# A change to a kernel

A Trainium2 kernel in raw Bass. Each change is traced through the code before it is run; then its result is given, and at the end why.

## The inputs

From the reference program:

~~~python
D_MODEL = 2048
BATCH = 1
SEQ = 256
DEPTH = 1
DIFF_HEADS = 8
DIFF_D = 64
NSA_HEADS = 8
NSA_KV = 2
NSA_GROUP = NSA_HEADS // NSA_KV
NSA_DK = 128
NSA_DV = 128
CMP_LEN = 32
CMP_STRIDE = 16
CMP_HIDDEN = 256
SLC_LEN = 64
SLC_TOPK = 16
WINDOW = 512
N_BUCKETS = 32
MAX_DISTANCE = 128
D_FF = 5632
CONV_W = 3
Q_BLOCK = 128
EPS = 1e-6
NEG = -1e30
FORCE = 1e30
TINY = 1e-30
DIFF_QK = DIFF_HEADS * 2 * DIFF_D
DIFF_V = DIFF_HEADS * 2 * DIFF_D
NSA_Q = NSA_HEADS * NSA_DK
NSA_K = NSA_KV * NSA_DK
NSA_V = NSA_KV * NSA_DV
N_GATES = NSA_HEADS * 3
SPLIT_SIZES = (DIFF_QK, DIFF_QK, DIFF_V, NSA_Q, NSA_K, NSA_V, NSA_K, NSA_V, NSA_K, NSA_V, N_GATES)
IN_COLS = 2 * DIFF_QK + DIFF_V + NSA_Q + 3 * (NSA_K + NSA_V) + N_GATES
MIX_WIDTH = DIFF_HEADS * 2 * DIFF_D + NSA_HEADS * NSA_DV
ATTN_WIDTH = D_MODEL // 2
HEAD_DIM = 64
N_Q_HEADS = ATTN_WIDTH // HEAD_DIM
N_KV_HEADS = 2
GROUP = N_Q_HEADS // N_KV_HEADS
KV_WIDTH = N_KV_HEADS * HEAD_DIM
WINDOW_2 = 128
BLOCK = 128
def setup_inputs(seed=0):
    out = dict(first_inputs(seed))
    for name, value in second_inputs(seed + 1).items():
        if name != "x":
            out[name + "_2"] = value
    return out
def setup_inputs(seed=0):
    import zlib
    import numpy as np
    out = dict(_drawn_inputs(seed))
    spreads = {}
    factors = {'lambda_q2': 8.0,
     'cmp_pos_k': 8.0,
     'conv_b': 5.884,
     'rnn_lb_logits_2': 8.0,
     'rnn_norm_gain_2': 3.908}
    for name, (base, spread) in spreads.items():
        noise = np.random.default_rng([zlib.crc32(name.encode()), seed]).standard_normal(out[name].shape)
        drawn = base * np.exp(spread * noise) if base else spread * noise
        out[name] = __import__('jax').numpy.asarray(drawn.astype(out[name].dtype))
    for name, factor in factors.items():
        out[name] = (out[name] * factor).astype(out[name].dtype)
    return out
~~~

## The kernel

This version passes the check below. Parts that the changes do not touch are left out, as marked.

~~~python
import math
import numpy as np
import concourse.bass as bass
from concourse import mybir
from contextlib import ExitStack
F32 = mybir.dt.float32
F32R = mybir.dt.float32r
I32 = mybir.dt.int32
ALU = mybir.AluOpType
ACT = mybir.ActivationFunctionType
AX = mybir.AxisListType
P = 128
D = 2048
S = 256
TT = S // P
KC = D // P
# ... lines 17 to 43 left out
NW = 512
TC = TILE // NW
FW = 256
FC = TILE // FW
FT = 2 * KC // FC
# ... lines 49 to 86 left out
LAST = slice(3 * NW, 4 * NW)
LAST_BANK = {"out1": 6, "down1b": 6, "out2": 2, "down2b": 6}
TURN_BANK = {"n2": (2, 3, 4, 5, 6, 7, 2, 3), "n3": (2, 3, 4, 5, 6, 7, 2, 3), "n4": (4, 5, 6, 7, 2, 3, 4, 5)}
FIRST = {"up1a": 4, "in2": 5, "up2a": 4}
def in1_block(n):
    k = max(k for k in range(len(IN1_BLOCKS)) if IN1_FIRST[k] <= n)
    return k, n - IN1_FIRST[k]
def out1_tile(n):
    m = n - IN1_TILES
    if m < 16:
        return [(0, q) for q in range(6)][m] if m < 6 else [(1, q) for q in range(6)][m - 6] if m < 12 else ((m - 12) // 2, 6 + m % 2)
    return m // 8, m % 8
OUT1_END = {109: 0, 111: 1, 119: 2}
def in2_block(n):
    k = max(k for k in range(len(IN2_BLOCKS)) if IN2_FIRST[k] <= n)
    return k, n - IN2_FIRST[k]
class Gemm:
    def __init__(self, kind, first, blocks, tiles, acc=0, turned=0):
        self.kind, self.first, self.blocks, self.tiles, self.acc = kind, first, blocks, tiles, acc
        self.turned = turned
def plan():
    out, n, acc, up = {}, 0, 0, 0
    order = [("in1", "mixed", 12, 8), ("out1", "tok", 4, 8),
             ("up1a", "feat", 12, FT), ("down1a", "tok", 4, 12), ("up1b", "feat", 10, FT), ("down1b", "tok", 4, 10),
             ("in2", "mixed", 11, 8), ("out2", "tok", 4, 8),
             ("up2a", "feat", 8, FT), ("down2a", "tok", 4, 16), ("up2b", "feat", 8, FT), ("down2b", "tok", 4, 16)]
    for name, kind, blocks, tiles in order:
        out[name] = Gemm(kind, n, blocks, tiles, up if kind == "feat" else acc, int(name in ("up1b", "down1b", "up2b", "down2b")))
        assert n % STAGES == 0
        n += blocks * tiles
        if kind == "tok":
            acc += blocks + int(name in NORMED)
        if kind == "feat":
            up += blocks
    return out
def buckets(d):
    half = NB_BUCKETS // 2
    if d < half:
        return d
    return min(half + int(math.log(d / half) / math.log(128 / half) * half), NB_BUCKETS - 1)
def shape_constants():
    i = np.arange(P)
    c = {}
    c["ident"] = np.eye(P, dtype=np.float32)
    onehot = np.zeros((NB_BUCKETS, SK), np.float32)
    for m in range(S):
        onehot[buckets(S - 1 - m), m] = 1.0
    c["onehot"] = onehot
    far = np.full((P, SK), 1e34, np.float32)
    for q in range(P):
        for lo, hi, off in ((0, 128, 0), (128, 256, 256), (256, 384, 256)):
            for col in range(lo, hi):
                d = off + q - col if lo != 0 else q - col
                if 0 <= d < P:
                    far[q, col] = d
    c["far"] = far
    ends = np.zeros((P, TT, NC), np.float32)
    for t in range(TT):
        for n in range(NC):
            ends[:, t, n] = (n * CMP_STRIDE + CMP_LEN - 1 <= t * P + i)
    c["cmp_keep"] = ends
    c["stack"] = np.tile(np.eye(32, dtype=np.float32), (4, 1))
    c["cmp_drop"] = ((1.0 - ends) * NEG).astype(np.float32)
    keep = np.zeros((P, 6, NARROW), np.float32)
    u, t = i[:, None] % NARROW, np.arange(NARROW)[None, :]
    keep[:, 0, :] = u == t
    for n, ln in enumerate(LEVELS[:5]):
        keep[:, n + 1, :] = (u // (2 * ln) == t // (2 * ln)) & (u % (2 * ln) < ln) & (t % (2 * ln) >= ln)
    c["keep"] = keep
    return c
def layout(a):
    return a
def build(nc, w, out, scratch, roots):
    G = plan()
    ctx = ExitStack()
    sems = {}
    def ev(name):
        if name not in sems:
            sems[name] = ctx.enter_context(nc.semaphore(name))
        return sems[name]
# ... lines 167 to 172 stand in the diff
        stage = sb("stage", [P, STAGES, TILE])
        whi = sb("whi", [P, SPLITS, TILE], F32R)
        wlo = sb("wlo", [P, SPLITS, TILE], F32R)
        x = sb("x", [P, TT, D])
        ident = sb("ident", [P, P])
        grow = sb("grow", [P, D])
        posT = sb("posT", [P, 2, CMP_LEN])
        small = sb("small", [P, 24])
        hstat = sb("hstat", [P, 3, 16])
        lbs = sb("lbs", [P, 48])
        half = sb("half", [P, 1])
        parts = sb("parts", [P, TT, 8])
        root_row = sb("root_row", [P, S])
        mixer1 = ExitStack()
        vc4 = sb("vc4", [P, NKV, P], F32, mixer1)
        ones = sb("ones", [P, P], F32, mixer1)
        gates = sb("gates", [P, TT, GATES], F32, mixer1)
        act1 = sb("act1", [P, KC, 2 * S], F32R, mixer1)
        DQK = sb("DQK", [P, 2, HD, S], F32, mixer1)
        NQ = sb("NQ", [P, HN, S], F32, mixer1)
        KCV = sb("KCV", [P, 4, S], F32, mixer1)
        KSW = sb("KSW", [P, 4, S], F32, mixer1)
        DV = sb("DV", [P, TT, 1024], F32, mixer1)
        VS = sb("VS", [P, TT, 256], F32, mixer1)
        VWG = sb("VWG", [P, TT, 256 + GATES], F32, mixer1)
        branch_out = sb("branch_out", [P, HN, S], F32, mixer1)
        bias = sb("bias", [P, 16, S], F32, mixer1)
        work = sb("work", [P, 7 * SK], F32, mixer1)
        pcs = sb("pcs", [P, TT, HN, 32], F32, mixer1)
        keepc = sb("keepc", [P, 2, TT, NC], F32, mixer1)
        cst = sb("cst", [P, 3, TT, HN], F32, mixer1)
        kcT = sb("kcT", [P, 32], F32, mixer1)
        hid = sb("hid", [P, 2, 2, 32], F32, mixer1)
        stack = sb("stack", [P, 32], F32, mixer1)
        mixer1.close()
        scores = work[:, 0:2 * SK].rearrange("p (m k) -> p m k", m=2)
        probs = work[:, 2 * SK:3 * SK]
        probsT = work[:, 3 * SK:7 * SK].rearrange("p (a k) -> p a k", a=4)
        vecs = DV[:, 0, 0:6 * P].rearrange("p (r j) -> p r j", r=6)
        lamv = work[:, 0:256].rearrange("p (a c) -> p a c", a=4)
        tab = work[0:NB_BUCKETS, 512:528]
        hot = work[0:NB_BUCKETS, 1024:1024 + SK]
        urow = work[0:16, 2048:2048 + SK]
        blocks = grow[:, :].rearrange("p (v l g c) -> p v l g c", v=2, l=CMP_LEN, g=NKV)
        cmpw = DQK[:, :, :, :].rearrange("p a c s -> p (a c s)").rearrange("p (r n) -> p r n", r=4)
        part = KCV[:, 0:2, :]
        w2 = KCV[:, 2:4, :].rearrange("p v (a n) -> p v a n", a=2)
        pcT = KCV[:, 0:2, :]
        logitsT = KCV[:, 0:2, :].rearrange("p k (t q) -> p k t q", t=TT)
        squares = KSW[:, 0, :]
# ... lines 223 to 229 stand in the diff
        IR = sb("IR", [P, TT, 1024], F32, mixer2)
        GR = sb("GR", [P, TT, 1024], F32, mixer2)
        attT = sb("attT", [P, HR * TT, P], F32, mixer2)
        sig_g = sb("sig_g", [P, TT, NW], F32, mixer2)
        sinks = sb("sinks", [P, 2, HA], F32, mixer2)
        mixer2.close()
        QAT = win[:, 0:2048].rearrange("p (c s) -> p c s", c=8)
        KD = win[:, 2048:2560].rearrange("p (v s) -> p v s", v=NKV)
        kdup = win[:, 2560:3072].rearrange("p (t v u d) -> p t v u d", t=TT, v=NKV, u=2)
        KV = win[:, 3072:3584].rearrange("p (t n) -> p t n", t=TT)
        far = win[:, 4096:4096 + SK]
        scores2 = win[:, 4480:4480 + 2 * SK].rearrange("p (a k) -> p a k", a=2)
        probsT2 = win[:, 5248:5248 + 2 * SK].rearrange("p (a k) -> p a k", a=2)
        key = win[:, 0:2048].rearrange("p (h s) -> p h s", h=HR)
        spans = win[:, 2048:4096]
        attC = win[:, 4096:4608].rearrange("p (r t) -> p r t", t=NARROW)
        qd2 = win[:, 5120:9216].rearrange("p (a h s) -> p a h s", a=2, h=HR)
        qd, QRT = qd2[:, 0, :, :], qd2[:, 1, :, :]
        o_rows = win[:, 2048:4096].rearrange("p (r j) -> p r j", j=P)
        crossT = sig_g[:, :, :].rearrange("p t n -> p (t n)").rearrange("p (h t) -> p h t", h=HR)
        keep = grow[:, 0:6 * NARROW].rearrange("p (l t) -> p l t", l=6)
        def spans_of(e, first=0, heads=HR):
            n = (HR * S) >> e
            at = slice(n // HR * first, n // HR * (first + heads))
            if e == 0:
# ... lines 255 to 271 stand in the diff
        PS = ctx.enter_context(nc.psum_tensor("PS", [P, 8, 512], F32))
        ln = {"dve": 0, "act": 0, "pool": 0}
        def then(eng, name, ins):
            ln[name] += 1
            ins.then_inc(ev("self_" + name), 1)
            eng.wait_ge(ev("self_" + name), ln[name])
        GAIN = {"n1": 0, "n2": 16, "n3": 32, "n4": 48, "attn": 64, "subln": 72, "rnn": 73, "one": 74}
        C_LB = 76
        def gain_of(turn, c):
            if turn == "mix1":
                at = GAIN["subln"] if c < HD else GAIN["one"]
            elif turn == "mix2":
                at = GAIN["attn"] + c if c < 8 else GAIN["rnn"]
            else:
                at = GAIN[turn] + c
            return cols[:, at:at + 1]
        def src_of(turn, t, c):
            if turn == "mix1":
                return DV[:, t, c * P:(c + 1) * P]
            if turn == "mix2":
                return wout[:, t, c * P:(c + 1) * P] if c < 8 else GR[:, t, (c - 8) * P:(c - 7) * P]
            return x[:, t, c * P:(c + 1) * P]
        WT = {"down1a": (w["w_down"][0], 0), "down1b": (w["w_down"][0], 24),
              "out2": (w["w_out_2"][0], 0),
              "down2a": (w["w_down_2"][0], 0), "down2b": (w["w_down_2"][0], 32)}
        UP = {"up1a": (w["w_up"][0], 0, F1, 256), "up1b": (w["w_up"][0], 12 * 256, F1, 256),
              "up2a": (w["w_up_2"][0], 0, 256, 512), "up2b": (w["w_up_2"][0], 8 * 512, 256, 512)}
        PAIRS = {"down1a": 2, "down1b": 0, "out2": 2, "down2a": 2, "down2b": 2}
        def width(name, b):
            return NW
        def used(n):
            return n + SPLITS
        def tok_order(eng, name, tile, take, before, defer, extra, ahead, beside=None):
            g, pairs = G[name], PAIRS[name]
            T = g.tiles
            def one(i, b, base, prev):
                for j in range(T):
                    if not (b == 0 and j < AHEAD and prev is None and before is None):
                        tile(i, b, j, base + j)
                    if j == SPLITS - 1:
                        if prev is not None and take is not None:
                            take(*prev)
                    if prev is None and before is not None and j in (3, 5, 7):
                        before((j - 3) // 2)
                    if prev is None and beside is not None and AHEAD <= j < AHEAD + 5:
                        beside(j - AHEAD)
            if pairs:
                for b in range(2):
                    one(0, b, g.first + b * T, (0, 0) if b else None)
                with eng.Fori(1, pairs) as i:
                    for b in range(2):
                        one(i, b, i * (2 * T) + (g.first + b * T), (i, 0) if b else (i - 1, 1))
            for b in range(2 * pairs, g.blocks):
                one(None, b, g.first + b * T, (None, b - 1) if b else None)
                if extra is not None:
                    extra(b)
            if name in NORMED:
                return None
            if defer:
                return lambda: take(None, g.blocks - 1)
            if ahead is not None:
                ahead()
            if take is not None:
                take(None, g.blocks - 1)
        def place(name, i, b):
            if i is None:
                return b * NW, b, b % 2, width(name, b)
            return i * (2 * NW) + b * NW, i * 2 + b, b, NW
        def span(start, size):
            return slice(start, start + size) if isinstance(start, int) else bass.ds(start, size)
        def turn_at(name, i, s):
            g = G[name]
            k = (g.first + s) // STAGES + 1
            return 16 * k if i is None else i * (2 * g.tiles // STAGES * 16) + 16 * k
        def region1_width(n):
            if n >= IN1_TILES:
                return TILE
            kind, _, wd = IN1_BLOCKS[in1_block(n)[0]]
            return TILE if kind == "feat" else TC * wd
        def in1_end(n):
# ... lines 352 to 383 left out
        def _(sp):
# ... lines 385 to 417 left out
            for n in range(REGION1_TILES):
                if n < IN1_TILES:
                    k, j = in1_block(n)
                    kind, col, wd = IN1_BLOCKS[k]
                    chunks = TC if kind == "tok" else FC
                    src = w["w_in"][0][chunks * j * P:chunks * (j + 1) * P, col:col + wd]
                else:
                    b, q = out1_tile(n)
                    chunks, wd, row = TC, NW, (TC * q + 8) % KC
                    src = w["w_out"][0][row * P:(row + TC) * P, b * NW:(b + 1) * NW]
                tile_in(n % STAGES, n, src.rearrange("(c p) n -> p c n", p=P),
                        stage[:, n % STAGES, 0:chunks * wd].rearrange("p (c n) -> p c n", c=chunks))
# ... lines 430 to 433 left out
            for n in range(IN2_TILES):
                k, j = in2_block(n)
                kind, col, wd = IN2_BLOCKS[k]
                chunks = TC if kind == "tok" else FC
                src = w["w_in_2"][0][chunks * j * P:chunks * (j + 1) * P, col:col + wd]
                tile_in(n % STAGES, G["in2"].first + n, src.rearrange("(c p) n -> p c n", p=P),
                        stage[:, n % STAGES, 0:chunks * wd].rearrange("p (c n) -> p c n", c=chunks))
# ... lines 441 to 451 left out
        def _(pool):
# ... lines 453 to 494 left out
            pool.wait_ge(ev("actlo_n1"), KC)
# ... lines 496 to 553 left out
        def _(act):
# ... lines 555 to 572 left out
            def passage(name, nxt, turn, nth):
# ... lines 574 to 583 left out
                split_turned(turn, range(8, KC), TURN_BANK[turn])
# ... lines 585 to 630 left out
            def split_turned(turn, chunks=range(KC), banks=range(8)):
                for c in chunks:
# ... lines 633 to 635 left out
            def feat(name, conv, before=None, beside=None):
                g = G[name]
                gT = gT1 if conv else gT2
# ... lines 639 to 706 left out
            split_turned("n1", range(12, KC))
# ... lines 708 to 955 left out
            def last_chunks(j):
                if j == 2:
                    split_turned("mix2", range(12, KC), MIX2_BANK)
# ... lines 959 to 967 left out
        def _(dve):
# ... lines 969 to 997 left out
            def feat(name, conv, before=None, beside=None):
                g = G[name]
                gT = gT1 if conv else gT2
# ... lines 1001 to 1083 left out
            def split_turned(turn, chunks=range(KC), banks=range(8)):
                for c in chunks:
# ... lines 1086 to 1119 left out
            def passage(name, add, nxt, turn):
# ... lines 1121 to 1141 left out
                split_turned(turn, range(12, KC), TURN_BANK[turn])
# ... lines 1143 to 1160 left out
            split_turned("n1", range(12, KC))
# ... lines 1162 to 1555 left out
            def last_chunks(j):
                if j == 2:
                    split_turned("mix2", range(12, KC), MIX2_BANK)
# ... lines 1559 to 1572 left out
        def _(pe):
# ... lines 1574 to 1612 left out
            def last_chunks(turn):
                n = {"n2": 0, "n3": 1, "n4": 2}[turn]
                pe.wait_ge(ev("actlo_" + turn), 4)
                turn_chunks(turn, range(12, KC))
                pe.wait_ge(ev("resid"), PIECES * n + 6)
                turn_chunks(turn, range(12, KC), t=1)
# ... lines 1619 to 1655 left out
            def feat(name, down=None, turned=None):
                g = G[name]
                def one(i, s):
# ... lines 1659 to 1662 left out
                    for j in range(FT):
# ... lines 1664 to 1666 left out
                        for c in range(FC):
# ... lines 1668 to 1670 left out
                            for f in range(2):
                                o = PS[:, 4 * (s ^ g.turned) + 2 * (j // (FT // 2)) + f, :]
                                at = slice(c * FW + f * P, c * FW + (f + 1) * P)
                                nc.tensor.matmul(o, whi[:, j % SPLITS, at], actu[:, k, :], start=k == 0, stop=False)
                            for f in range(2):
                                o = PS[:, 4 * (s ^ g.turned) + 2 * (j // (FT // 2)) + f, :]
                                at = slice(c * FW + f * P, c * FW + (f + 1) * P)
                                last = nc.tensor.matmul(o[:, S:2 * S], wlo[:, j % SPLITS, at], actu[:, k, 0:S],
                                                        start=False, stop=k == KC - 1)
# ... lines 1680 to 1686 left out
            def first_turn(t, chunks):
                for c in chunks:
# ... lines 1689 to 1703 left out
            first_turn(0, range(10, KC))
            first_turn(1, range(10, KC))
            def other_vectors():
                pe.wait_ge(ev("actlo_n1"), KC)
# ... lines 1708 to 1720 left out
            def in1_tile(n):
# ... lines 1722 to 1732 left out
                if kind == "feat":
                    for c in range(FC):
# ... lines 1735 to 1738 left out
                        for f in range(2):
                            o, at = PS[:, bank + f, :], slice(c * FW + f * P, c * FW + (f + 1) * P)
                            last = nc.tensor.matmul(o[:, S:2 * S], wlo[:, s, at], act1[:, at_k, 0:S], start=False, stop=at_k == KC - 1)
# ... lines 1742 to 1744 left out
            def tok_tile(bank, s, wd, first):
                for c in range(TC):
                    at_k = first + c
                    h, l = whi[:, s, c * wd:(c + 1) * wd], wlo[:, s, c * wd:(c + 1) * wd]
                    for t in range(TT):
# ... lines 1750 to 1753 left out
                        last = nc.tensor.matmul(o, al, h, start=False, stop=at_k == KC - 1)
                return last
            def out1_here(n):
                b, q = out1_tile(n)
                if q == 0:
# ... lines 1759 to 1762 left out
                    if b == 3:
                        pe.wait_ge(ev("actlo_mix1"), KC)
# ... lines 1765 to 1946 left out
            tok("down1a", gT1, "up1a")
            feat("up1b", "down1a")
            tok("down1b", gT1, "up1b")
            passage("down1b", "n3")
            def in2_tile(n):
# ... lines 1952 to 1968 left out
                if kind == "feat":
                    for c in range(FC):
                        at_k = FC * j + c
                        for f in range(2):
                            o, at = PS[:, banks[f], :], slice(c * FW + f * P, c * FW + (f + 1) * P)
                            nc.tensor.matmul(o, whi[:, s, at], act2[:, at_k, :], start=at_k == 0, stop=False)
                        for f in range(2):
                            o, at = PS[:, banks[f], :], slice(c * FW + f * P, c * FW + (f + 1) * P)
                            last = nc.tensor.matmul(o[:, S:2 * S], wlo[:, s, at], act2[:, at_k, 0:S], start=False, stop=at_k == KC - 1)
                else:
                    for t in range(TT):
                        if t == 1 and j == 0 and k >= 14:
                            pe.wait_ge(ev("in2_tok"), 2 * TOK_NO[k - 1] + 1)
                        for c in range(TC):
# ... lines 1983 to 1985 left out
                            ah, al = act2[:, at_k, t * P:(t + 1) * P], act2[:, at_k, S + t * P:S + (t + 1) * P]
                            nc.tensor.matmul(o, ah, h, start=at_k == 0, stop=False)
                            nc.tensor.matmul(o, ah, l, start=False, stop=False)
                            last = nc.tensor.matmul(o, al, h, start=False, stop=at_k == KC - 1)
# ... lines 1990 to 1992 left out
            def key_turn():
                pe.wait_ge(ev("kdup"), 1)
                pe.wait_ge(ev("actlo_n3"), KC)
# ... lines 1996 to 2123 left out
            tok("out2", act2, turned="mix2", between=last_turned)
            passage("out2", "n4")
            feat("up2a", turned="n4")
            tok("down2a", gT2, "up2a")
            feat("up2b", "down2a")
            tok("down2b", gT2, "up2b")
# ... lines 2130 to 2152 left out
~~~

## The check

Each version is built for the chip and then run in the instruction-level simulator with its race detector on. The run must end, and the outputs must be finite and agree with the reference within bounds. A version can fail by a data race, a semaphore race, a deadlock, NaN or inf, wrong values, a read of memory that it has not written, or a refusal by the build. The simulator fills memory that was never written with NaN and refuses most reads of bytes that still belong to an earlier tile.

## Change 1, to the kernel above

~~~diff
--- before.py
+++ after.py
@@ -167,6 +167,8 @@
     with ctx:
         def sb(name, shape, dt=F32, on=ctx):
             return on.enter_context(nc.sbuf_tensor(name, shape, dt))
+        def spaced(name, chunks, gap, on):
+            return sb(name, [P, chunks, 2 * S + gap // 4], F32R, on)[:, :, 0:2 * S]
         cols = sb("cols", [P, 96])
         convT = sb("convT", [P, 4, 2 * F1 // P])
         stat = sb("stat", [P, 2, 16])
@@ -223,7 +225,7 @@
         rootd = KSW[:, 3, :].rearrange("p (t q) -> p t q", t=TT)
         mixer2 = ExitStack()
         sb("behind2", [P, 1728 // 4], F32, mixer2)
-        act2 = sb("act2", [P, KC, 2 * S], F32R, mixer2)
+        act2 = spaced("act2", KC, 32, mixer2)
         win = sb("win", [P, 9216], F32, mixer2)
         wout = sb("wout", [P, TT, 1024], F32, mixer2)
         FRT = sb("FRT", [P, HR, S], F32, mixer2)
@@ -255,17 +257,17 @@
                 return FRT[:, :, :].rearrange("p h s -> p (h s)")[:, at]
             return spans[:, 2048 - 2 * n:2048 - n][:, at]
         ups = ExitStack()
-        actu = sb("actu", [P, KC, 2 * S], F32R, ups)
+        actu = spaced("actu", KC, 32, ups)
         ups.close()
         acts = {"n1": act1, "mix1": act1, "n2": actu, "n3": act2, "mix2": act2, "n4": actu}
         ffn = ExitStack()
         sb("act_place", [P, KC * 2 * S + 1728 // 4], F32R, ffn)
         yacc = sb("yacc", [P, TT, D], F32, ffn)
         both = ExitStack()
-        gT1 = sb("gT1", [P, 24, 2 * S], F32R, both)
+        gT1 = spaced("gT1", 24, 64, both)
         pre = sb("pre", [P, 4, S + 2], F32, both)
         both.close()
-        gT2 = sb("gT2", [P, 32, 2 * S], F32R, ffn)
+        gT2 = spaced("gT2", 32, 16, ffn)
         ffn.close()
         lowsum = grow[:, 0:4 * S].rearrange("p (a s) -> p a s", a=4)
         post = grow[:, 4 * S:8 * S].rearrange("p (a s) -> p a s", a=4)
~~~

### Trace

1. Hunks in order.
 - `spaced` is new: it allocates `[P, chunks, 2*S + gap//4]` in F32R and returns `[:, :, 0:2*S]`.
 - `act2`: row pitch 2048 to 2080 bytes, 16 chunks, in `mixer2`.
 - `actu`: the same pitch, in `ups`.
 - `gT1`: pitch 2112, 24 chunks, in `both`; this moves `pre`.
 - `gT2`: pitch 2064, 32 chunks, in `ffn`.
 - No semaphore, PSUM bank or instruction is altered.

2. Space. `mixer1`, `mixer2`, `ups` and `ffn` are closed after allocation and so overlay one another from one base. Offsets per partition:
 - `mixer1`: `vc4` 1024, `ones` 512 and `gates` 192 make 1728, then `act1` to 34496, `DQK` 50880, `NQ` 59072, `KCV` 63168, `KSW` 67264, `DV` 75456, `VS` 77504, `VWG` 79744, `branch_out` 87936, `bias` 104320, `work` 115072, and the small tiles to about 118320.
 - `mixer2` now: 1728 + 33280 = 35008, `win` 71872, `wout` 80064, `FRT` 88256, `IR` 96448, `GR` 104640, `attT` 112832, `sig_g` 116928, `sinks` 117056 (8 heads in FRT and attT, 16 in sinks).
 - `ffn` now: `act_place` 34496, `yacc` 50880, `gT2` 50880 + 66048 = 116928.

 Each stays below `mixer1`, so the peak does not grow.

3. Does `actu` leave its place? It spans 16 * 2080 = 33280 bytes, under the 34496 of `act_place`. `yacc` is untouched by it. Chunk 15 moves from 30720–32768 to 31200–33248. Both lie over chunks 14 and 15 of `act1`, and a normalised row needs every column of out1, which uses all chunks. That part closes.

4. Does `act2` leave it? Chunk 15 starts at 1728 + 15 * 2080 = 32928 and its data end at 34976. `yacc` starts at 34496, so 480 bytes of the chunk now lie on `yacc[:, 0, 0:120]`. In the chunk these are elements 392 to 511: the low half, tokens 136 to 255, hence part of t = 1 only.

5. Can that write meet a read of `yacc`? The n3 turn follows `passage("down1b", "n3")`. In the PE, `pe.wait_ge(ev("resid"), PIECES * n + 6)` stands before `turn_chunks(turn, range(12, KC), t=1)`. The low part of t = 1 follows that transpose, so it follows six residual pieces of this passage. The overlapped bytes belong to t = 0, columns 0 to 119, presumably an early piece. The lines that read `yacc` and increment `resid` are left out, so this order is probable, not proved.

6. In the second FFN, `tok("out2", act2, turned="mix2", ...)` precedes `up2a` and `down2a` on the PE. The down2 results enter `yacc` after out2 has read `act2`. No overlap in time is printed.

7. `win` moves by 512 bytes against `gT1`. `far` is `win[:, 4096:4480]`: 35008 + 16384 = 51392 to 52928. `gT1` chunk 0 holds 50880 to 52928. The old `far` lay in the same chunk, so an early DMA of `far` meets no other chunk. `sinks` at 116928 begins just where `gT2` ends, as before at 116416, so this neighbourhood is kept.

8. `pre` moves from 100032–104160 to 101568–105696. The old place was wholly in `bias`; the new tail, 104320 to 105696, lies on `scores` in `work`. Slot 3 starts at 104664, so its padding columns also lie there. Its conv contents come in up1a, after the n2 passage, while `scores` serves the first mixer. An early clear of the padding could race; the lines that clear it are left out. Against `mixer2` it meets `attT` as well as `GR`.

9. Is the returned slice legal as an operand? Printed uses index it as `actu[:, k, :]` and `act2[:, at_k, S + t * P:...]`: partitions still come from dim 0, and each chunk's 512 elements are contiguous. Pitches 2080, 2112 and 2064 are multiples of 4; the Trainium skill's SBUF page asks for a start aligned to the element size. The gap is never written and no printed operand reaches it. Dynamic slices of access patterns already occur on the DRAM side through `span`. A hidden flattening of chunks would be refused; none is printed.

10. Weighing. No certain fault appears. The riskiest new access is the `act2` chunk 15 write over `yacc[:, 0, 0:120]`, which the printed `resid` wait appears to hold behind the residual. Second is the padding of `pre` over `scores`, which would be a data race if cleared early. The matching 512-byte growth of `act2` and `gT2` keeps the other neighbourhoods. The forecast is a pass, with a data race as the main alternative.

Verdict before the run: it passes the check (chance of passing: 80 in 100).

### Result

The version read memory that it had not written, or went out of bounds.

~~~text
RuntimeError: Attempt to read data for sbuf tensor act2 (id: 43) accessed memory that's potentially conflicting with
  - yacc (line 169, 
~~~

## Trying a fix

Step 4 found the overlap; step 5 wrongly trusted it. The cut message names `act2` (id: 43), the tensor read, and `yacc`, allocated through line 169 (`sb`). `act_place` still reserves the unspaced size, 512 bytes short. It must reserve the spaced chunks, which also realigns `win` with `yacc`.

~~~diff
--- before.py
+++ after.py
@@ -262,5 +262,5 @@
         acts = {"n1": act1, "mix1": act1, "n2": actu, "n3": act2, "mix2": act2, "n4": actu}
         ffn = ExitStack()
-        sb("act_place", [P, KC * 2 * S + 1728 // 4], F32R, ffn)
+        sb("act_place", [P, KC * (2 * S + 32 // 4) + 1728 // 4], F32R, ffn)
         yacc = sb("yacc", [P, TT, D], F32, ffn)
         both = ExitStack()
~~~

`act_place` now ends at 35008, exactly where `act2` ends, so `yacc` shares no byte with it. `gT1` starts at 51392, again level with `far`; `gT2` ends at 117440, below the roughly 118320 of `mixer1`. New risks are `sinks` under the last `gT2` chunk, likely dead by then, and `pre` moving to 102080 through 106208, further over `scores`; its padding clear is in left-out lines. A pass is likelier than that second fault. Chance of passing: 77 in 100.

The patched version passed the check.

The run confirms the wider `act_place`; it was not run on a chip. This cures the fault: `act2` and `yacc` share no byte, and all four spacings stay. It moves `yacc` and what follows it in `ffn` up by 512 bytes per partition without raising the peak, so `yacc` now also lies over the first 512 bytes of `NQ`. The forecast's "likely dead by then" for `sinks` and its worry over `pre` rest on left-out lines; the run reported no fault at either.

## Why change 1 failed

The rule is the check's: most reads of bytes that still belong to another tile are refused. Before the change, `act2` ended at 34496, exactly where `act_place` let `yacc` begin, so no order between their accesses was needed. On a chip, wrong values would need a write to one tensor between the other's write and its read of those bytes; the printed lines do not settle whether one falls there.

The trace in hindsight. Step 4 had the exact collision, and its sums hold. Step 5 asked only whether the write of chunk 15 waits for reads of `yacc`, and rested on "presumably an early piece". It never asked whose bytes a later read of `act2` would find. Step 10 carried that on with "No certain fault appears" and by naming a data race as the main alternative.

Step 6 spoke of order only and settled nothing about ownership.

Step 8's suspicion about `pre` is not borne out: the patched version moves `pre` still further over `scores` and passes. Step 10's "matching 512-byte growth of `act2` and `gT2`" kept `sinks` just behind `gT2`, which was not needed: in the patched version `sinks` lies under the last chunk of `gT2`.

To carry over. When a tensor's pitch is widened in hand-overlaid SBUF, recompute its end against every tensor whose place was chosen from the old size, for instance through a filler such as `act_place`. For any new overlap, ask who owns the bytes at each later read as well as whether the write is ordered.
